# Expert-weight streaming: four-chunk loads for the middle turns, with the weight array regrouped on the host to match the slots

A Trainium2 kernel in raw Bass, reviewed for correctness before it was run.

## The reference

~~~python
import jax, jax.numpy as jnp
from jax import lax
import numpy as np
D_MODEL = 1024
BATCH = 1
SEQ = 256
DEPTH = 1
NORM_EPS = 1e-5
GLA_HEADS = 4
GLA_DK = 128
GLA_DV = 256
GLA_GATE_RANK = 16
GLA_TAU = 16.0
GLA_CHUNK = 64
SWA_Q_HEADS = 16
SWA_KV_HEADS = 2
SWA_GROUP = SWA_Q_HEADS // SWA_KV_HEADS
SWA_HEAD_DIM = 64
SWA_WINDOW = 128
ROPE_THETA = 10000.0
N_EXPERTS = 32
TOP_K = 4
D_FF = D_MODEL
SWIGLU_LIMIT = 7.0
SWIGLU_ALPHA = 1.702
MOE_BLOCK = 256
SPLIT_SIZES = (
    GLA_HEADS * GLA_DK,
    GLA_HEADS * GLA_DK,
    GLA_HEADS * GLA_DV,
    GLA_HEADS * GLA_DV,
    GLA_GATE_RANK,
    SWA_Q_HEADS * SWA_HEAD_DIM,
    SWA_KV_HEADS * SWA_HEAD_DIM,
    SWA_KV_HEADS * SWA_HEAD_DIM,
    D_MODEL,
    D_MODEL,
)
D_IN = sum(SPLIT_SIZES)
kernel_name = "hybrid_gla_swa_sink_moe"
def rms_norm(x, g):
    xf = x.astype(jnp.float32)
    y = xf * lax.rsqrt(jnp.mean(xf * xf, axis=-1, keepdims=True) + NORM_EPS)
    return (y * g.astype(jnp.float32)).astype(x.dtype)
def rope(x, pos):
    half = x.shape[-1] // 2
    inv_freq = ROPE_THETA ** (-jnp.arange(half, dtype=jnp.float32) / half)
    ang = pos.astype(jnp.float32)[:, None] * inv_freq[None, :]
    cos = jnp.cos(ang)[None, :, None, :]
    sin = jnp.sin(ang)[None, :, None, :]
    xf = x.astype(jnp.float32)
    x1, x2 = xf[..., :half], xf[..., half:]
    return jnp.concatenate([x1 * cos - x2 * sin, x2 * cos + x1 * sin], axis=-1).astype(x.dtype)
def gla_chunked(q, k, v, log_g):
    bsz, s, h, dk = q.shape
    dv = v.shape[-1]
    c = GLA_CHUNK
    n = s // c
    def to_chunks(t):
        return t.astype(jnp.float32).reshape(bsz, n, c, h, t.shape[-1]).transpose(1, 0, 3, 2, 4)
    qc = to_chunks(q) * (GLA_DK ** -0.5)
    kc, vc, gc = to_chunks(k), to_chunks(v), to_chunks(log_g)
    causal = jnp.tril(jnp.ones((c, c), dtype=bool))
    def step(state, inp):
        q_c, k_c, v_c, g_c = inp
        b = jnp.cumsum(g_c, axis=-2)
        diff = b[..., :, None, :] - b[..., None, :, :]
        decay = jnp.exp(jnp.where(causal[:, :, None], diff, -jnp.inf))
        scores = jnp.einsum('bhtsd,bhsd->bhts', q_c[..., :, None, :] * decay, k_c)
        o = (jnp.einsum('bhts,bhsv->bhtv', scores, v_c)
             + jnp.einsum('bhtd,bhdv->bhtv', q_c * jnp.exp(b), state))
        b_last = b[..., -1:, :]
        state = (jnp.exp(b_last[..., 0, :])[..., None] * state
                 + jnp.einsum('bhsd,bhsv->bhdv', k_c * jnp.exp(b_last - b), v_c))
        return state, o
    state0 = jnp.zeros((bsz, h, dk, dv), jnp.float32)
    _, o = lax.scan(step, state0, (qc, kc, vc, gc))
    return o.transpose(1, 0, 3, 2, 4).reshape(bsz, s, h, dv)
def swa_with_sinks(q, k, v, sinks):
    bsz, s, _, d = q.shape
    w = SWA_WINDOW
    nb = s // w
    qb = q.reshape(bsz, nb, w, SWA_KV_HEADS, SWA_GROUP, d)
    def band(t):
        tb = t.reshape(bsz, nb, w, SWA_KV_HEADS, d)
        prev = jnp.pad(tb[:, :-1], ((0, 0), (1, 0), (0, 0), (0, 0), (0, 0)))
        return jnp.concatenate([prev, tb], axis=2)
    kband, vband = band(k), band(v)
    scores = jnp.einsum('bnqhgd,bnkhd->bnhgqk', qb, kband).astype(jnp.float32) * (d ** -0.5)
    blk = jnp.arange(nb)[:, None, None]
    q_pos = blk * w + jnp.arange(w)[None, :, None]
    k_pos = (blk - 1) * w + jnp.arange(2 * w)[None, None, :]
    valid = (k_pos >= 0) & (k_pos <= q_pos) & (q_pos - k_pos < w)
    scores = jnp.where(valid[None, :, None, None], scores, -jnp.inf)
    sink = sinks.astype(jnp.float32).reshape(SWA_KV_HEADS, SWA_GROUP)[None, None, :, :, None, None]
    m = jnp.maximum(jnp.max(scores, axis=-1, keepdims=True), sink)
    p = jnp.exp(scores - m)
    denom = jnp.sum(p, axis=-1, keepdims=True) + jnp.exp(sink - m)
    probs = (p / denom).astype(v.dtype)
    out = jnp.einsum('bnhgqk,bnkhd->bnqhgd', probs, vband)
    return out.reshape(bsz, s, SWA_Q_HEADS * d)
def moe_ffn(h, w_router, b_router, w_e1, b_e1, w_e2, b_e2):
    bsz, s, d = h.shape
    t = bsz * s
    hf = h.reshape(t, d)
    logits = (hf @ w_router + b_router).astype(jnp.float32)
    top_v, top_i = lax.top_k(logits, TOP_K)
    gates = jax.nn.softmax(top_v, axis=-1)
    a = t * TOP_K
    flat_e = top_i.reshape(a)
    flat_tok = jnp.repeat(jnp.arange(t, dtype=jnp.int32), TOP_K)
    flat_w = gates.reshape(a)
    order = jnp.argsort(flat_e)
    se, stok, sw = flat_e[order], flat_tok[order], flat_w[order]
    counts = jnp.bincount(flat_e, length=N_EXPERTS)
    padded = ((counts + MOE_BLOCK - 1) // MOE_BLOCK) * MOE_BLOCK
    start = jnp.cumsum(counts) - counts
    pend = jnp.cumsum(padded)
    pstart = pend - padded
    dest = pstart[se] + (jnp.arange(a, dtype=jnp.int32) - start[se])
    n_blocks = -(-a // MOE_BLOCK) + N_EXPERTS
    rows = n_blocks * MOE_BLOCK
    ptok = jnp.zeros((rows,), jnp.int32).at[dest].set(stok)
    pw = jnp.zeros((rows,), jnp.float32).at[dest].set(sw)
    block_e = jnp.minimum(
        jnp.searchsorted(pend, jnp.arange(n_blocks) * MOE_BLOCK, side='right'), N_EXPERTS - 1)
    def expert_block(args):
        tok, e = args
        xb = hf[tok]
        u = xb @ w_e1[e] + b_e1[e]
        x_glu = jnp.minimum(u[..., ::2], SWIGLU_LIMIT)
        x_lin = jnp.clip(u[..., 1::2], -SWIGLU_LIMIT, SWIGLU_LIMIT)
        act = x_glu * jax.nn.sigmoid(SWIGLU_ALPHA * x_glu) * (x_lin + 1.0)
        return act @ w_e2[e] + b_e2[e]
    ys = lax.map(expert_block, (ptok.reshape(n_blocks, MOE_BLOCK), block_e))
    ys = ys.reshape(rows, d) * pw[:, None].astype(ys.dtype)
    y = jax.ops.segment_sum(ys, ptok, num_segments=t)
    return y.reshape(bsz, s, d)
def setup_inputs(seed: int = 0) -> dict:
    key = jax.random.key(seed)
    ks = jax.random.split(key, 20)
    f32 = jnp.float32
    L = DEPTH
    def nrm(k, shape, scale):
        return jax.random.normal(k, shape, f32) * scale
    return {
        "x": nrm(ks[0], (BATCH, SEQ, D_MODEL), 1.0),
        "g_mix": 1.0 + nrm(ks[1], (L, D_MODEL), 0.02),
        "w_in": nrm(ks[2], (L, D_MODEL, D_IN), D_MODEL ** -0.5),
        "b_in": nrm(ks[3], (L, D_IN), 0.02),
        "w_gla_gate": nrm(ks[4], (L, GLA_GATE_RANK, GLA_HEADS * GLA_DK), GLA_GATE_RANK ** -0.5),
        "b_gla_gate": nrm(ks[5], (L, GLA_HEADS * GLA_DK), 0.5),
        "g_gla_head": 1.0 + nrm(ks[6], (L, GLA_DV), 0.02),
        "w_gla_out": nrm(ks[7], (L, GLA_HEADS * GLA_DV, D_MODEL), (GLA_HEADS * GLA_DV) ** -0.5),
        "sinks": nrm(ks[8], (L, SWA_Q_HEADS), 1.0),
        "w_swa_out": nrm(ks[9], (L, SWA_Q_HEADS * SWA_HEAD_DIM, D_MODEL), (SWA_Q_HEADS * SWA_HEAD_DIM) ** -0.5),
        "w_out": nrm(ks[10], (L, D_MODEL, D_MODEL), D_MODEL ** -0.5),
        "g_ffn": 1.0 + nrm(ks[11], (L, D_MODEL), 0.02),
        "w_router": nrm(ks[12], (L, D_MODEL, N_EXPERTS), D_MODEL ** -0.5),
        "b_router": nrm(ks[13], (L, N_EXPERTS), 0.01),
        "w_e1": nrm(ks[14], (L, N_EXPERTS, D_MODEL, 2 * D_FF), D_MODEL ** -0.5),
        "b_e1": nrm(ks[15], (L, N_EXPERTS, 2 * D_FF), 0.01),
        "w_e2": nrm(ks[16], (L, N_EXPERTS, D_FF, D_MODEL), D_FF ** -0.5),
        "b_e2": nrm(ks[17], (L, N_EXPERTS, D_MODEL), 0.01),
        "g_final": 1.0 + nrm(ks[18], (D_MODEL,), 0.02),
    }
def reference(x, g_mix, w_in, b_in, w_gla_gate, b_gla_gate, g_gla_head, w_gla_out, sinks,
              w_swa_out, w_out, g_ffn, w_router, b_router, w_e1, b_e1, w_e2, b_e2, g_final):
    bsz, s, _ = x.shape
    pos = jnp.arange(s, dtype=jnp.int32)
    for l in range(DEPTH):
        h = rms_norm(x, g_mix[l])
        proj = h @ w_in[l] + b_in[l]
        parts = []
        off = 0
        for size in SPLIT_SIZES:
            parts.append(proj[..., off:off + size])
            off += size
        gq, gk, gv, gr, g_lr, sq, sk, sv, gate_a, gate_b = parts
        log_g = jax.nn.log_sigmoid((g_lr @ w_gla_gate[l] + b_gla_gate[l]).astype(jnp.float32)) / GLA_TAU
        o_a = gla_chunked(gq.reshape(bsz, s, GLA_HEADS, GLA_DK),
                          gk.reshape(bsz, s, GLA_HEADS, GLA_DK),
                          gv.reshape(bsz, s, GLA_HEADS, GLA_DV),
                          log_g.reshape(bsz, s, GLA_HEADS, GLA_DK))
        o_a = o_a * lax.rsqrt(jnp.mean(o_a * o_a, axis=-1, keepdims=True) + NORM_EPS) \
            * g_gla_head[l].astype(jnp.float32)
        o_a = o_a.reshape(bsz, s, GLA_HEADS * GLA_DV).astype(x.dtype) * jax.nn.silu(gr)
        y_a = o_a @ w_gla_out[l]
        q = rope(sq.reshape(bsz, s, SWA_Q_HEADS, SWA_HEAD_DIM), pos)
        k = rope(sk.reshape(bsz, s, SWA_KV_HEADS, SWA_HEAD_DIM), pos)
        v = sv.reshape(bsz, s, SWA_KV_HEADS, SWA_HEAD_DIM)
        y_b = swa_with_sinks(q, k, v, sinks[l]) @ w_swa_out[l]
        mixed = jax.nn.sigmoid(gate_a) * y_a + jax.nn.sigmoid(gate_b) * y_b
        x = x + mixed @ w_out[l]
        x = x + moe_ffn(rms_norm(x, g_ffn[l]), w_router[l], b_router[l],
                        w_e1[l], b_e1[l], w_e2[l], b_e2[l])
    return rms_norm(x, g_final)
_drawn_inputs = setup_inputs
def setup_inputs(seed=0):
    import zlib
    import numpy as np
    out = dict(_drawn_inputs(seed))
    spreads = {}
    factors = {'g_gla_head': 3.36, 'sinks': 3.502, 'b_e1': 8.0, 'b_e2': 8.0, 'g_final': 2.907}
    for name, (base, spread) in spreads.items():
        noise = np.random.default_rng([zlib.crc32(name.encode()), seed]).standard_normal(out[name].shape)
        drawn = base * np.exp(spread * noise) if base else spread * noise
        out[name] = __import__('jax').numpy.asarray(drawn.astype(out[name].dtype))
    for name, factor in factors.items():
        out[name] = (out[name] * factor).astype(out[name].dtype)
    return out
~~~

## The kernel before

This version passed the check below.

Parts that the change does not touch are left out, as marked.

~~~python
from contextlib import ExitStack
import numpy as np
import concourse.bass as bass
from concourse import mybir
ALU = mybir.AluOpType
ACT = mybir.ActivationFunctionType
F32 = mybir.dt.float32
F32R = mybir.dt.float32r
BF16 = mybir.dt.bfloat16
U32 = mybir.dt.uint32
I32 = mybir.dt.int32
AX_X = mybir.AxisListType.X
P = 128
D = 1024
SEQ = 256
TT = SEQ // P
KT = D // P
EPS = 1e-5
GH, GDK, GDV = 4, 128, 256
TAU = 16.0
GSCALE = GDK ** -0.5
CLAMP = 38.0
RANK = 16
QH, HD = 16, 64
KVW = 256
HALF = HD // 2
QSCALE = HD ** -0.5
HG = 4
NGRP = QH // HG * TT
NEG = -1e30
NE = 32
TOPK = 4
SLOTS = 64
PASSES = SEQ // SLOTS
LIMIT = 7.0
ALPHA = 1.702
FT = D // P
BW = 512
NSLOT = 16
SLOTW = 2048
RING0 = 10
W_SLOTS = [1, 2, 4, 6, 8]
H_SLOTS = [3, 5, 7, 9]
HTL_SLOT = 0
CHW = 2 * SLOTW
NCHUNK = NSLOT // 2
CH1, CH2 = 4, 2
CH = CH1 + CH2
UNROLL = 4
BY_HALF = 4
AH = BW // 2
F_ORDER = [0, 1, 4, 5, 2, 3, 6, 7]
PLACE = [6, 7, 4, 5, 0, 1, 2, 3, 8, 9, 10, 11]
HELD = len(PLACE)
EARLY = [c for c in range(HELD) if RING0 // 2 <= PLACE[c] < NCHUNK]
MIDDLE = sorted((c for c in range(HELD) if PLACE[c] < RING0 // 2), key=PLACE.__getitem__)
C_HT, C_X, C_SQ, C_FREE = 8, 9, 10, 11
MIDDLE.insert(1, C_SQ)
FREE_AT = 20
def place(n):
    return PLACE[n % HELD]
BLOCKS = ["sq0", "sq1", "skv", "gq", "gk", "gv0", "gv1", "gr0", "gr1", "ga0", "ga1", "gb0", "gb1",
          "glao0", "glao1", "swao0", "swao1", "wo0", "wo1"]
NB = len(BLOCKS)
NU = 2 * NB
KH = KT // 2
GATES_DONE = 2 * (BLOCKS.index("gb1") + 1)
SKVW = KVW + RANK
TOKEN_MAJOR = {"sq0", "sq1", "skv", "gv0", "gv1", "gr0", "gr1", "wo0", "wo1"}
BIAS_ROWS = ["sq0", "sq1", "skv", "gv0", "gv1", "gr0", "gr1"]
NPJ = 3
C_GMIX, C_BQ, C_BK, C_BGA, C_BGB, C_BGATE, C_GFFN, C_BLR = 0, 8, 12, 16, 24, 32, 36, 44
C_EPS = 45
NCV = 46
R_SINK, R_HEAD, R_ROUTER = 0, 16, 272
NROW = 304
T_ID = 0
T_ONE = T_ID + P
T_SWA = T_ONE + P
T_DIAG = T_SWA + SEQ
T_COS = T_DIAG + 32
T_SIN = T_COS + TT * HALF
T_TRI = T_SIN + TT * HALF
T_IOTA = T_TRI + P
T_THR = T_IOTA + SLOTS
T_HOT = T_THR + PASSES
NTAB = T_HOT + NE
def tables():
    t = np.zeros((P, NTAB), np.float32)
    p = np.arange(P)[:, None]
    t[:, T_ID:T_ID + P] = np.eye(P)
    s = np.arange(SEQ)[None, :]
    t[:, T_SWA:T_SWA + SEQ] = np.where((s > p) & (s <= p + P), 0.0, NEG)
    t[:, T_DIAG:T_DIAG + 32] = np.arange(32)[None, :] >= p % 32
    inv = np.float32(10000.0) ** (-np.arange(HALF, dtype=np.float32) / np.float32(HALF))
    for i in range(TT):
        ang = (np.arange(P, dtype=np.float32) + np.float32(P * i))[:, None] * inv[None, :]
        t[:, T_COS + i * HALF:T_COS + (i + 1) * HALF] = np.cos(ang)
        t[:, T_SIN + i * HALF:T_SIN + (i + 1) * HALF] = np.sin(ang)
    t[:, T_TRI:T_TRI + P] = p < np.arange(P)[None, :]
    t[:, T_ONE:T_ONE + P] = 1.0
    t[:, T_IOTA:T_IOTA + SLOTS] = np.arange(SLOTS)[None, :]
    t[:, T_THR:T_THR + PASSES] = np.arange(PASSES)[None, :] * SLOTS
    t[:, T_THR] = -1.0
    t[:, T_HOT:T_HOT + NE] = np.arange(NE)[None, :] == p % NE
    return t
def program(nc, x, wblk, wskv, wgate, cv, rows, brow, tab, wrout, be1, be2, gfin, wexp, out):
    with ExitStack() as ctx:
        def sb(name, shape, dt=F32):
            return ctx.enter_context(nc.sbuf_tensor(name, shape, dt))
        def sem(name):
            return ctx.enter_context(nc.semaphore(name))
        shapes = {"HT": [P, KT, SEQ], "GV": [P, TT, D], "GR": [P, TT, D], "SQ": [P, TT, D], "SQR": [P, TT, D]}
        with ExitStack() as rounded:
            slots_R = [rounded.enter_context(nc.sbuf_tensor(f"slot{n}_R", [P, SLOTW], F32R)) for n in range(NSLOT)]
            HT_R, GV_R, GR_R = [
                rounded.enter_context(nc.sbuf_tensor(name + "_R", shapes[name], F32R)) for name in ("HT", "GV", "GR")]
            rounded.enter_context(nc.sbuf_tensor("not_rounded", [P, 2 * D], F32R))
            SQ_R, SQR_R = [
                rounded.enter_context(nc.sbuf_tensor(name + "_R", shapes[name], F32R)) for name in ("SQ", "SQR")]
        ring = sb("ring", [P, NSLOT * SLOTW])
        EXT = sb("EXT", [P, (HELD - NCHUNK) * CHW])
        EXT0, EXT1, EXT2 = (EXT[:, n * CHW:(n + 1) * CHW] for n in range(3))
        HT = EXT0[:, 0:SLOTW].rearrange("p (k t) -> p k t", k=KT)
        GV = EXT0[:, SLOTW:CHW].rearrange("p (i d) -> p i d", i=TT)
        GR = EXT1[:, 0:SLOTW].rearrange("p (i d) -> p i d", i=TT)
        X = EXT1[:, SLOTW:CHW].rearrange("p (i d) -> p i d", i=TT)
        SQ = EXT2[:, 0:SLOTW].rearrange("p (i d) -> p i d", i=TT)
        SQR = EXT2[:, SLOTW:CHW].rearrange("p (i d) -> p i d", i=TT)
        MX = sb("MX", [P, 4 * D])
        SIG = MX[:, 0:D]
        KVRAW = MX[:, D:D + TT * KVW].rearrange("p (i d) -> p i d", i=TT)
        KD = MX[:, D + TT * KVW:2 * D].rearrange("p (i d) -> p i d", i=TT)
        PTf = MX[:, 2 * D:2 * D + 3 * BW]
        PTG = PTf.rearrange("p (h b t) -> p h b t", h=GH, b=3)
        KTf = MX[:, 2 * D + 3 * BW:4 * D]
        KTT = KTf.rearrange("p (g t) -> p g t", g=2)
        WRT = sb("WRT", [P, KT * NE + P])
        WR = WRT[:, 0:KT * NE].rearrange("p (k e) -> p k e", k=KT)
        TRIB = WRT[:, KT * NE:KT * NE + P].bitcast(BF16).rearrange("p (n t) -> p n t", n=2)
        BRW = sb("BRW", [P, 2, BW])
        CV = sb("CV", [P, NCV])
        ROW = sb("ROW", [P, NROW])
        TAB = sb("TAB", [P, NTAB])
        BE1 = sb("BE1", [3 * NE, 2 * D], BF16)
        SM = sb("SM", [P, 72])
        tail = [RING0 * SLOTW]
        def in_tail(n):
            tail[0] += n
            assert tail[0] <= NSLOT * SLOTW
            return ring[:, tail[0] - n:tail[0]]
        GQT, GKT, B, W0, W1, W2, TMP = [in_tail(GH * SEQ) for _ in range(7)]
        SS = in_tail(2 * HG * SEQ).rearrange("p (b h s) -> p b h s", b=2, h=HG)
        PTS = in_tail(2 * HG * SEQ).rearrange("p (b h s) -> p b h s", b=2, h=HG)
        WG = in_tail(GH * GDK)
        LRT = in_tail(SEQ)
# ... lines 157 to 161 left out
        S_SS, S_VAR, S_SD, S_RS = small(0, 2), small(2, 2), small(4, 2), small(6, 2)
        S_MX = [small(10 + 4 * b, 4) for b in range(2)]
        S_NM = [small(18 + 4 * b, 4) for b in range(2)]
        S_SUM = [small(26 + 4 * b, 4) for b in range(2)]
        S_DS = [small(34 + 4 * b, 4) for b in range(2)]
        S_ES = [small(42 + 4 * b, 4) for b in range(2)]
        S_DEN = [small(50 + 4 * b, 4) for b in range(2)]
        S_RD = [small(58 + 4 * b, 4) for b in range(2)]
        S_GS, S_GVAR, S_GSD, S_GRS = (TAB[:, T_COS + 8 * n:T_COS + 8 * n + 8] for n in range(4))
        S_LR = SM[:, 10:10 + TT * RANK].rearrange("p (i r) -> p i r", i=TT)
        S_V8 = [small(10 + 8 * i, 8) for i in range(TT)]
        S_RP = SM[:, 26:30].bitcast(BF16).rearrange("p (i n) -> p i n", i=TT)
        S_RE = small(30, 2)
        S_NV = [small(32 + i, 1) for i in range(TT)]
        S_ES4 = [small(34 + i, 1) for i in range(TT)]
        S_EG = [small(36 + 4 * i, 4) for i in range(TT)]
        S_GT = [small(44 + 4 * i, 4) for i in range(TT)]
        S_RG = [small(52 + i, 1) for i in range(TT)]
        S_CNT, S_NP, S_CMP = small(54, 1), small(55, 1), small(56, PASSES)
        S_SQ, S_PRE = small(66, 4), small(70, 1)
        DEAD = TAB[:, T_ONE:T_IOTA]
        IDX = [DEAD[:, 608 + 8 * i:616 + 8 * i].bitcast(U32) for i in range(TT)]
        NBI = DEAD[:, 624:625].bitcast(I32)
        RSR, DIAG = SIG[:, 0:SEQ], SIG[:, BW:BW + SEQ]
        def feature(t):
            return t[:].rearrange("p i d -> p (i d)").rearrange("p (k t) -> p k t", k=KT)
        def slot(s, rounded=False):
            return slots_R[s][:] if rounded else ring[:, s * SLOTW:(s + 1) * SLOTW]
        HTL, HTL_R = (slot(HTL_SLOT, r).rearrange("p (k t) -> p k t", k=KT) for r in (False, True))
        qT = feature(SQ)
# ... lines 192 to 197 left out
        RK = WRT[:, 0:TT * 129].rearrange("p (i e) -> p i e", i=TT)
        GT_ = WRT[:, 264:264 + TT * NE].rearrange("p (i e) -> p i e", i=TT)
        AT = DEAD[:, 0:BW]
        OH = AT[:, 0:TT * TOPK * NE].rearrange("p (i k e) -> p i k e", i=TT, k=TOPK)
        OG = OH
        LGP = AT[:, 0:SEQ]
        LG = AT[:, 256:256 + TT * NE].rearrange("p (i e) -> p i e", i=TT)
        BIG = AT[:, 320:320 + TT * NE].rearrange("p (i e) -> p i e", i=TT)
        MK = AT[:, 384:384 + TT * NE // 2].bitcast(BF16).rearrange("p (i e) -> p i e", i=TT)
        SGM = [AT[:, h * AH:(h + 1) * AH] for h in range(2)]
        SELG = AT[:, AH:2 * AH].rearrange("p (i r c) -> p i r c", i=TT, r=2)
        SEL = DEAD[:, BW:BW + SLOTS].bitcast(BF16).rearrange("p (i c) -> p i c", i=TT)
        SELE = DEAD[0:3 * NE, BW + SLOTS:BW + SLOTS + SLOTS // 2].bitcast(BF16)
        END0, END1 = (ring[:, PLACE[c] * CHW:(PLACE[c] + 1) * CHW] for c in range(2))
        GF = END0[:, 0:D]
        XG = END0[:, D:3 * D].rearrange("p (i d) -> p i d", i=TT)
        OUTB = END1[:, 0:2 * D].rearrange("p (i d) -> p i d", i=TT)
# ... lines 215 to 217 left out
        SELT = BRW[:, 0, 0:SEQ]
        GLU = BRW[:, 1, 0:AH]
        LIN = ROW[:, R_HEAD:R_HEAD + AH]
        XP = [MX[:, n * D:(n + 1) * D].bitcast(BF16).rearrange("p (i d) -> p i d", i=TT) for n in range(3)]
        XTf, Y = MX[:, 3 * D:3 * D + BW], MX[:, 3 * D + BW:4 * D]
        XT = XTf.rearrange("p (k c) -> p k c", k=KT)
        REST = [XTf, Y]
        KVf = KVRAW.rearrange("p i d -> p (i d)")
        KDf = KD.rearrange("p i d -> p (i d)")
        MIX = [SIG[:, 0:BW], SIG[:, BW:D], KVf, KDf]
        GB = [PTf[:, 0:BW], PTf[:, BW:D], PTf[:, D:D + BW], KTf]
        PS = ctx.enter_context(nc.psum_tensor("PS", [P, 8, 512], F32))
# ... lines 230 to 264 left out
        top_ready, eg_ready, mask_ready, rank_full, gat_ready, gatT_full, gatT_ready, np_ready = (
            sem("top_ready"), sem("eg_ready"), sem("mask_ready"), sem("rank_full"), sem("gat_ready"), sem("gatT_full"), sem("gatT_ready"), sem("np_ready"))
        slot_in = [sem(f"slot_in{s}") for s in range(HELD)]
        half_in = sem("half_in")
        c3_in, c4_in = sem("c3_in"), sem("c4_in")
        half_used = sem("half_used")
        resid_done, cnt_read = sem("resid_done"), sem("cnt_read")
        chunk_used = sem("chunk_used")
        sel_ready, xg_full, xt_ready = sem("sel_ready"), sem("xg_full"), sem("xt_ready")
        u_read, glu_ready, sgm_ready, act_ready = sem("u_read"), sem("glu_ready"), sem("sgm_ready"), sem("act_ready")
# ... lines 275 to 284 left out
        def w_slot(u):
            return (u - (NU - len(W_SLOTS))) % len(W_SLOTS)
        def w_unit(u, rounded=False):
            return slot(W_SLOTS[w_slot(u)], rounded)[:, 0:unit_width(u)]
        def h_unit(u, rounded=False):
            return slot(H_SLOTS[(u - (NU - len(H_SLOTS))) % len(H_SLOTS)], rounded)[:, 0:unit_width(u)]
        def unit_width(u):
            return KH * (SKVW if BLOCKS[u // 2] == "skv" else BW)
        def split_done(eng, u):
            eng.wait_ge(lo_v, u + 1)
            if u == 0:
                eng.wait_ge(lo_p, 1)
        def landed(eng, u):
            fills = sum(w_slot(n) == w_slot(u) for n in range(u + 1))
            eng.wait_ge(unit_in[w_slot(u)], 16 * fills)
        def slot_of(c):
            s = place(c)
            if s < NCHUNK:
                return s, ring[:, s * CHW:(s + 1) * CHW]
            return s, EXT[:, (s - NCHUNK) * CHW:(s - NCHUNK + 1) * CHW]
        def chunk_in(c):
            return wexp[c // 2, :, (c % 2) * CHW:(c % 2 + 1) * CHW]
        def pair_of(c):
            s, t = place(c), place(c + 1)
            assert t == s + 1
            if s < NCHUNK:
                return s, t, ring[:, s * CHW:(s + 2) * CHW]
            return s, t, EXT[:, (s - NCHUNK) * CHW:(s - NCHUNK + 2) * CHW]
        def multiplied(eng, u):
            if u % 2 == 0:
                eng.wait_ge(first_used, u // 2 + 1)
            else:
                eng.wait_ge(pj_full[u % NPJ], u // NPJ + 1)
        def evacuated(eng, u):
            eng.wait_ge(pj_free[u % NPJ], u // NPJ + 1)
        @block.sync
        def _(sp):
            for i in range(TT):
                sp.dma_start(X[:, i, :], x[i * P:(i + 1) * P, :]).then_inc((x_in, x_in1)[i], 16)
            def bias(n):
                sp.dma_start(BRW[:, n % 2, :], brow[n:n + 1, :].partition_broadcast(P)).then_inc(bias_in[n % 2], 16)
            def first_chunk(c):
                s, dst = slot_of(c)
                if c == 0:
                    sp.wait_ge(gla_o, GH)
                    sp.wait_ge(sw_o, NGRP)
                if c == C_SQ:
                    multiplied(sp, 2 * BLOCKS.index("swao1") + 1)
                elif c in MIDDLE:
                    for n in (2 * s, 2 * s + 1):
                        if n in W_SLOTS:
                            multiplied(sp, NU - len(W_SLOTS) + W_SLOTS.index(n))
                        elif n in H_SLOTS:
                            multiplied(sp, NU - len(H_SLOTS) + H_SLOTS.index(n))
                sp.dma_start(dst, chunk_in(c)).then_inc(slot_in[s], 16)
                if c % CH == CH - 1:
                    sp.sem_inc(half_in, 16)
            early = 0
            for u in range(NU):
# ... lines 344 to 363 left out
                for n in range(2, len(BIAS_ROWS)):
                    last = BLOCKS.index(BIAS_ROWS[n - 2])
                    if u == 2 * last + 7:
                        evacuated(sp, 2 * last)
                        evacuated(sp, 2 * last + 1)
                        bias(n)
                if u >= GATES_DONE + 2 and (u - GATES_DONE) % 2 == 0 and early < len(EARLY):
                    first_chunk(EARLY[early])
                    early += 1
            assert early == len(EARLY)
            def load(c, turn=0):
                s, dst = slot_of(c)
                n = turn * (UNROLL * CH) + c
                sp.wait_ge(chunk_used, n - HELD + 1)
                if n >= NE * CH - 3:
                    half = CHW // 2
                    rest_in = (c3_in, c4_in, half_in)[n - NE * CH + 3]
                    sp.dma_start(dst[:, 0:half], chunk_in(n)[:, 0:half]).then_inc(slot_in[s], 16)
                    sp.dma_start(dst[:, half:CHW], chunk_in(n)[:, half:CHW]).then_inc(rest_in, 16)
                    return
                sp.dma_start(dst, chunk_in(n)).then_inc(slot_in[s], 16)
                if c % (UNROLL * CH) == UNROLL * CH - 3:
                    sp.sem_inc(c3_in, 16)
                elif c % (UNROLL * CH) == UNROLL * CH - 2:
                    sp.sem_inc(c4_in, 16)
                if c % CH == CH - 1:
                    sp.sem_inc(half_in, 16)
            def load_pair(turn, p0, c):
                even, odd, dst = pair_of(c)
                sp.wait_ge(chunk_used, turn * (UNROLL * CH) + c + 1 - HELD + 1)
                sp.dma_start(dst, wexp[p0 + c // 2]).then_inc(slot_in[even], 16)
                sp.sem_inc(slot_in[odd], 16)
                if c == UNROLL * CH - 4:
                    sp.sem_inc(c3_in, 16)
                elif c == UNROLL * CH - 2:
                    sp.sem_inc(c4_in, 16)
                if c % CH == CH - 2:
                    sp.sem_inc(half_in, 16)
            def load_body(turn, p0):
                for c in range(0, UNROLL * CH, 2):
                    load_pair(turn, p0, c)
            for c in MIDDLE:
                first_chunk(c)
            sp.wait_ge(lgp_full, 1)
            first_chunk(C_HT)
            sp.wait_ge(resid_done, 1)
            sp.wait_ge(ssq1, 2 * TT)
            sp.wait_ge(xp3, 2 * TT)
            first_chunk(C_X)
            def refill_by_half(n):
                s, dst = slot_of(n + HELD)
                src = chunk_in(n + HELD)
                half = CHW // 2
                sp.wait_ge(half_used, n + 1)
                sp.dma_start(dst[:, 0:half], src[:, 0:half]).then_inc(slot_in[s], 16)
                sp.wait_ge(chunk_used, n + 1)
                sp.dma_start(dst[:, half:CHW], src[:, half:CHW]).then_inc(slot_in[s], 16)
            for n in range(BY_HALF):
                refill_by_half(n)
            for n in range(HELD + BY_HALF, 2 * UNROLL * CH - HELD):
                load(n)
            for c in range(HELD, 2 * HELD, 2):
                load_pair(1, UNROLL * CH // 2, c)
            last = NE // UNROLL - 1
            with sp.Fori(2, last) as i:
                load_body(i, i * (UNROLL * CH // 2))
            for c in range(0, UNROLL * CH - CH, 2):
                load_pair(last, last * (UNROLL * CH // 2), c)
            for c in range(UNROLL * CH - CH, UNROLL * CH):
                load(c, last)
            sp.wait_ge(np_ready, 1)
            passes = sp.value_load(NBI[0:1, 0:1], min_val=1, max_val=PASSES)
            with sp.If(passes > 1):
                sp.wait_ge(c3_in, 16 * (NE // UNROLL))
                sp.wait_ge(c4_in, 16 * (NE // UNROLL))
                sp.wait_ge(half_in, 16 * NE)
                with sp.Fori(1, passes) as b:
                    with sp.Fori(0, NE // UNROLL) as i:
                        load_body(b * (NE // UNROLL) + i, i * (UNROLL * CH // 2))
            sp.wait_ge(y_ready, passes * NE)
            sp.dma_start(GF, gfin.partition_broadcast(P)).then_inc(gfin_in, 16)
            for i in range(TT):
                sp.wait_ge(out_ready, i + 1)
                sp.dma_start(out[i * P:(i + 1) * P, BW:D], OUTB[:, i, BW:D]).then_inc(out_done, 16)
                if i == 0:
                    sp.wait_ge(out_a, 1)
                    sp.dma_start(out[0:P, 0:BW], OUTB[:, 0, 0:BW]).then_inc(out_done, 16)
            sp.wait_ge(out_done, 2 * 16 * TT)
        @block.gpsimd
        def _(pool):
            nc.gpsimd.memset(PTG[:], 0.0).then_inc(gla_zero, 1)
            pool.wait_ge(hi_ready, 1)
            half = unit_width(0) // 2
            nc.gpsimd.tensor_tensor(w_unit(0, True)[:, half:2 * half], w_unit(0)[:, half:2 * half],
                                    h_unit(0, True)[:, half:2 * half].bitcast(F32), ALU.subtract).then_inc(lo_p, 1)
            pool.wait_ge(row_in, 48)
            def gr_finish(u):
                n, m = (u - 14) // 2, u % 2
                part = GR[:, m, n * BW:(n + 1) * BW]
                pool.wait_ge(gr_sig, u - 13)
# ... lines 464 to 491 left out
        def _(pe):
# ... lines 493 to 514 left out
            def dense(i, hooks={}):
# ... lines 516 to 520 left out
                for kh in range(2):
# ... lines 522 to 524 left out
                    if name[:2] == "wo":
                        pe.wait_ge(mix_lo, 2 * (kh + 1))
                    def chain(dst, left, right):
                        for k in range(KH):
                            for a, b in ((0, 0), (1, 0), (0, 1)):
                                last = mm(dst, left(k, a), right(k, b), start=(kh == 0 and k == 0 and a + b == 0 and first),
                                          stop=(kh == 1 and k == KH - 1 and b == 1), skip_group_check=True)
                        return last
                    for half in range(2):
# ... lines 534 to 558 left out
            def first_block():
                banks = [pj_bank(), pj_bank()]
                terms = ((0, 0, 0), (0, 1, 0), (1, 0, 0), (0, 0, 1), (1, 1, 0), (1, 0, 1))
                for u, a, b in terms:
# ... lines 563 to 567 left out
                    for k in range(KH):
                        if k % 2 == 0 and a + b == 0:
                            pe.wait_ge(ht_hi, 2 * u + k // 2 + 1)
                        elif k % 2 == 0 and a:
                            pe.wait_ge(ht_ready, 2 * u + k // 2 + 1)
                        for half in range(2):
                            last = mm(bk(banks[half]), HT2[a][:, KH * u + k, half * P:(half + 1) * P],
                                      w[:, k * BW:(k + 1) * BW], start=(u + a + b + k == 0),
                                      stop=(u == 1 and b == 1 and k == KH - 1), skip_group_check=True)
                            if b == 1 and k == KH - 1 and (u or half):
                                last.then_inc(pj_full[banks[half]] if u else first_used, 1)
            first_block()
# ... lines 580 to 604 left out
            def scores(n):
# ... lines 606 to 613 left out
                for hh in range(HG):
                    h = HG * g4 + hh
                    p0 = (h % 2) * HD
                    last = mm(PS[:, 4 + hh % 2, (hh // 2) * SEQ:(hh // 2) * SEQ + ns],
                              qT[p0:p0 + HD, h // 2, i * P:(i + 1) * P],
                              KTT[p0:p0 + HD, h // (QH // 2), 0:ns], start=True, stop=True)
                last.then_inc(sw_s, 1)
            def probs_t(n):
# ... lines 622 to 659 left out
            def gla_scores():
# ... lines 661 to 663 left out
                for h in range(GH):
                    w0, w1, w2 = (w[:, h * SEQ:(h + 1) * SEQ] for w in (W0, W1, W2))
                    gq, gk = GQT[:, h * SEQ:(h + 1) * SEQ], GKT[:, h * SEQ:(h + 1) * SEQ]
                    mm(PS[:, 4 + h, 0:P], w0[:, 0:P], w0[:, P:SEQ], start=True, stop=True)
                    for i in range(TT):
                        c = P + i * P
                        t0 = i * P
                        mm(PS[0:64, 4 + h, c:c + 64], w1[:, t0:t0 + 64], w1[:, t0 + 64:t0 + 128], start=True, stop=True)
                        for q in range(2):
                            s0 = t0 + 64 * q
                            mm(PS[64 * q:64 * q + 32, 4 + h, c + 64:c + 96], w2[:, s0:s0 + 32], w2[:, s0 + 32:s0 + 64],
                               start=True, stop=True)
                        for q in range(4):
# ... lines 677 to 701 left out
            def new_x_t(n, tiles=range(TT)):
                for i in tiles:
                    evacuated(pe, 2 * (NB - 2 + n) + i)
                    for k in range(KH * n, KH * (n + 1)):
                        q = 2 * (k % 2) + i
                        last = nc.tensor.transpose(PS[:, 4 + k // 2, q * P:(q + 1) * P], X[:, i, k * P:(k + 1) * P], ident)
                        if i == TT - 1 and k % 2 == 1:
                            last.then_inc(xnT_full, 1)
            def part_logits(n):
# ... lines 711 to 784 left out
            FIRST = 0
            HALVED = [place(n) for n in range(BY_HALF)]
            def chunk(turn, n):
                s, data = slot_of(n)
                per_turn = UNROLL * CH // HELD
                halves = 1 if s in HALVED and not (turn is FIRST and n < HELD) else 0
                pe.wait_ge(slot_in[s], 16 * (turn * per_turn + n // HELD + 1 + halves))
                return data
            def final_chunk(turns, n):
                s, data = slot_of(n)
                per_turn = UNROLL * CH // HELD
                assert n // HELD + 1 == per_turn
                pe.wait_ge(slot_in[s], 16 * per_turn * turns + 16 * (s in HALVED))
                return data
            def first_product(w, c, halfway=None, early=False):
                for kk in range(4):
                    if halfway and kk == 2:
                        halfway()
                    k = 4 * (c % 2) + kk
                    last = both_halves(4 + c // 2, XT[:, k, :], w[:, kk * D:(kk + 1) * D], False, k == KT - 1)
                    if early and kk == 1:
                        last.then_inc(half_used, 1)
                return last
            def expert_start(turn, j):
                e = turn * UNROLL + j
                pe.wait_ge(sele_ready, e + 1)
                pe.wait_ge(selT_a, e + 1)
                pe.wait_ge(selT_b, e + 1)
                if not (turn is FIRST and j == 0):
                    pe.wait_ge(xt_ready, e + 1)
                for h in range(2):
                    both_halves(4 + h, SELE, BE1[:, h * D:(h + 1) * D], True, False)
                if turn is FIRST and j == 0:
                    pe.wait_ge(xt_ready, 1)
                early = turn is FIRST and j == 0
                last = first_product(chunk(turn, j * CH + 0), 0, early=early)
                pe.wait_ge(y_ready, e + 1)
                for g in range(2):
                    last = mm(PS[g * SLOTS:(g + 1) * SLOTS, 6, :], SELE, BE2[:, g, :], start=True, stop=False)
                last.then_inc(chunk_used, 1)
                scatter(0)
                first_product(chunk(turn, j * CH + 1), 1, early=early).then_inc(chunk_used, 1)
                scatter(1).then_inc(scattered, 1)
                first_product(chunk(turn, j * CH + 2), 2, early=early).then_inc(chunk_used, 1)
                pe.wait_ge(act_ready, 2 * e + 2)
                activation_t(0)
# ... lines 831 to 834 left out
            def expert_end(done, weights, successor=True, halves=None, early=False):
# ... lines 836 to 838 left out
                w = weights(3)
                first_product(w, 3, (lambda: pe.wait_ge(c3_in, halves)) if halves is not None else None, early).then_inc(chunk_used, 1)
                w = weights(CH1)
                pe.wait_ge(at_ready[0], done)
# ... lines 843 to 847 left out
                if halves is not None:
                    pe.wait_ge(c4_in, halves)
                second(w, range(2, 4)).then_inc(chunk_used, 1)
                if successor:
                    pe.wait_ge(selT_a, done + 1)
# ... lines 853 to 857 left out
                if not successor:
                    last.then_inc(xg_full, 1)
                pe.wait_ge(half_in, 16 * done)
                second(w, range(6, FT)).then_inc(chunk_used, 1)
            def turn_of(turn):
                for j in range(UNROLL):
                    expert_start(turn, j)
# ... lines 865 to 882 left out
        def _(act):
# ... lines 884 to 917 left out
            fn(LRT[0:RANK, :], PS[0:RANK, 3, 0:SEQ], ACT.Copy).then_inc(lr_ready, 1)
            def feature_major(i, dst, c, func):
                for half in range(2):
                    u = 2 * i + half
# ... lines 922 to 982 left out
            for n in range(NGRP + 1):
# ... lines 984 to 994 left out
                if n >= 5:
                    gr_sigmoid(n + 9)
            def high_t(dst, full, done):
                for a in range(4):
                    act.wait_ge(full, a + 1)
                    fn(dst[:, 2 * a:2 * a + 2, :], PS[:, 4 + a, :].rearrange("p (k t) -> p k t", k=2), ACT.Copy).then_inc(done, 1)
            act.wait_ge(gr_ready, 3)
            act.wait_ge(gr_last, 1)
# ... lines 1003 to 1096 left out
        def _(dve):
# ... lines 1098 to 1135 left out
            rest(3)
            def bias_part(part, dst, raw, base, done):
                places = [dst[(base + n) % 3 * NE:((base + n) % 3 + 1) * NE] for n in range(3)]
                if part == 2:
# ... lines 1140 to 1147 left out
            def biases2(part):
                dve.wait_ge(be_in, 32)
                bias_part(part, BE2, BE2R, 1, be2_ready)
            def token_major(u, dst, w, done=None):
                i = u // 2
                n = BIAS_ROWS.index(BLOCKS[i])
# ... lines 1154 to 1160 left out
            sin = TAB[:, T_SIN:T_SIN + TT * HALF].rearrange("p (i d) -> p i d", i=TT)
            def rotate(src, dst, n, i, done):
                t1 = SIG[:, 0:n * HALF].rearrange("p (h d) -> p h d", h=n)
                t2 = SIG[:, BW:BW + n * HALF].rearrange("p (h d) -> p h d", h=n)
# ... lines 1165 to 1172 left out
                link(v.tensor_tensor(t2, src[:, :, 0, :], s, ALU.mult))
                for d in dst:
                    last = v.tensor_tensor(d[:, :, 1, :], t1, t2, ALU.add)
                last.then_inc(done, 1)
# ... lines 1177 to 1295 left out
            DECAY_SLOTS = [2, 3, 5, 7]
            for n in range(NGRP + 2):
                u = 10 + n
                evac = u % 2 == 1 and u < 18
                if evac:
                    dst, c = (GV, (u - 10) // 2 * BW) if u < 14 else (GR, (u - 14) // 2 * BW)
                    token_major(u - 1, dst[:, 0, c:c + BW], BW)
                if n == NGRP + 1:
                    gr_finish()
                if n < NGRP:
                    swa_mask(n)
                if evac:
                    token_major(u, dst[:, 1, c:c + BW], BW)
                rest(n + 13)
                if n < NGRP:
# ... lines 1311 to 1488 left out
            passes = dve.value_load(NBI[0:1, 0:1], min_val=1, max_val=PASSES)
            with dve.Fori(0, passes) as b:
                with dve.Fori(0, NE) as e:
                    done = b * NE + e
                    dve.wait_ge(chunk_used, done * CH + 1)
                    v.tensor_tensor(SEL, iota, spread(RK[:, :, bass.ds(done + 1, 1)]), ALU.is_equal).then_inc(sel_ready, 1)
                    v.tensor_tensor(SELG, iota2, spread2(RK[:, :, bass.ds(done, 1)]), ALU.is_equal).then_inc(selg_raw, 1)
# ... lines 1496 to 1498 left out
                    for h in range(2):
                        n = done * 2 + h + 1
                        dve.wait_ge(chunk_used, done * CH + 2 * (h + 1))
                        dve.wait_ge(act_ready, n)
                        v.tensor_scalar(GLU, PS[:, 4 + h, 0:AH], LIMIT, None, ALU.min).then_inc(glu_ready, 1)
# ... lines 1504 to 1519 left out
                    v.tensor_tensor(XT, scale_bank(4), XT, ALU.mult).then_inc(xt_ready, 1)
                    dve.wait_ge(chunk_used, done * CH + CH)
                    v.tensor_copy(Y, bk(6)).then_inc(y_ready, 1)
            dve.wait_ge(gfin_in, 16)
# ... lines 1524 to 1537 left out
def kernel(**inputs):
    import concourse.bacc as bacc
    from concourse.bass_utils import run_bass_kernel_spmd
    f = {k: np.asarray(a) for k, a in inputs.items()}
    x = f["x"].reshape(SEQ, D)
    w_in, b_in = f["w_in"][0], f["b_in"][0]
    at = {}
# ... lines 1545 to 1549 left out
    def units(w):
        return w.reshape(2, KH, P, -1).transpose(0, 2, 1, 3).reshape(2, P, -1)
    def columns(name):
        if name[:2] in ("gl", "sw", "wo"):
# ... lines 1554 to 1558 left out
    def feature_columns(a):
        return a.reshape(-1, P).T
    s0 = at["sk"]
    lr0 = at["lr"]
    cv = np.zeros((P, NCV), np.float32)
    for c, a in ((C_GMIX, f["g_mix"][0]), (C_BQ, b_in[at["gq"]:at["gq"] + 512]), (C_BK, b_in[at["gk"]:at["gk"] + 512]),
                 (C_BGA, b_in[at["ga"]:at["ga"] + D]), (C_BGB, b_in[at["gb"]:at["gb"] + D]),
                 (C_BGATE, f["b_gla_gate"][0]), (C_GFFN, f["g_ffn"][0])):
        cv[:, c:c + a.size // P] = feature_columns(a)
    cv[:, C_EPS] = EPS
    brow = np.zeros((len(BIAS_ROWS), BW), np.float32)
    for n, name in enumerate(BIAS_ROWS):
        if name == "skv":
            brow[n, 0:KVW] = b_in[s0:s0 + KVW]
            brow[n, KVW:SKVW] = b_in[lr0:lr0 + RANK]
        else:
            c = at[name[:2]] + int(name[2]) * BW
            brow[n] = b_in[c:c + BW]
    sinks = f["sinks"][0].reshape(QH // HG, 2, 2).transpose(0, 2, 1).reshape(-1)
    rows = np.concatenate([sinks, f["g_gla_head"][0], f["b_router"][0]])[None, :]
    w1 = f["w_e1"][0].reshape(NE, 2, 4, P, 2, 2, AH, 2).transpose(0, 5, 1, 3, 2, 4, 7, 6).reshape(NE, CH1, P, CHW)
    w2 = f["w_e2"][0].reshape(NE, FT, P, D)[:, F_ORDER].reshape(NE, CH2, 4, P, D).transpose(0, 1, 3, 2, 4).reshape(NE, CH2, P, CHW)
    arrays = {
        "x": x,
        "wblk": np.concatenate([units(columns(n)) for n in BLOCKS if n != "skv"]),
        "wskv": units(np.concatenate([w_in[:, s0:s0 + KVW], w_in[:, lr0:lr0 + RANK]], axis=1)),
        "wgate": f["w_gla_gate"][0],
        "cv": cv,
        "rows": rows,
        "brow": brow,
        "tab": tables(),
        "wrout": f["w_router"][0].reshape(KT, P, NE).transpose(1, 0, 2),
        "be1": f["b_e1"][0].reshape(NE, 2, 2, AH, 2).transpose(0, 2, 1, 4, 3).reshape(NE, 2 * D),
        "be2": f["b_e2"][0],
        "gfin": f["g_final"][None, :],
        "wexp": np.concatenate([w1, w2], axis=1).reshape(NE * CH // 2, 2, P, CHW).transpose(0, 2, 1, 3).reshape(-1, P, 2 * CHW),
    }
    arrays = {k: np.ascontiguousarray(a) for k, a in arrays.items()}
    nc = bacc.Bacc("TRN2", target_bir_lowering=False, num_devices=1, dynamic_dma_scratch_size=1024)
    args = [nc.dram_tensor(k, a.shape, F32, kind="ExternalInput").ap() for k, a in arrays.items()]
    out = nc.dram_tensor("out", (SEQ, D), F32, kind="ExternalOutput").ap()
    program(nc, *args, out)
    res = run_bass_kernel_spmd(nc, [arrays], core_ids=[0])
    return res.results[0]["out"].reshape(1, SEQ, D)
~~~

## The change

The expert weights move from HBM into twelve held chunk slots. This version loads four neighbouring slots with one 8 MiB DMA in the steady-state turns, where the previous version loaded two slots with 4 MiB. The host stores `wexp` in groups of four chunks, ordered inside each group by the slot each chunk goes to, so a group is one contiguous row per partition on both sides. Single-chunk and pair loads stay at the start and in the last two turns, where shorter transfers give the TensorEngine data sooner, and they index the new layout through `place(c) % 4`.

~~~diff
--- before.py
+++ after.py
@@ -302,15 +302,23 @@
             if s < NCHUNK:
                 return s, ring[:, s * CHW:(s + 1) * CHW]
             return s, EXT[:, (s - NCHUNK) * CHW:(s - NCHUNK + 1) * CHW]
         def chunk_in(c):
-            return wexp[c // 2, :, (c % 2) * CHW:(c % 2 + 1) * CHW]
+            n = place(c) % 4
+            return wexp[c // 4, :, n * CHW:(n + 1) * CHW]
         def pair_of(c):
             s, t = place(c), place(c + 1)
             assert t == s + 1
             if s < NCHUNK:
                 return s, t, ring[:, s * CHW:(s + 2) * CHW]
             return s, t, EXT[:, (s - NCHUNK) * CHW:(s - NCHUNK + 2) * CHW]
+        def four_of(c):
+            four = sorted(place(n) for n in range(c, c + 4))
+            s = four[0]
+            assert c % 4 == 0 and s % 4 == 0 and four[3] == s + 3
+            if s < NCHUNK:
+                return ring[:, s * CHW:(s + 4) * CHW]
+            return EXT[:, (s - NCHUNK) * CHW:(s - NCHUNK + 4) * CHW]
         def multiplied(eng, u):
             if u % 2 == 0:
                 eng.wait_ge(first_used, u // 2 + 1)
             else:
@@ -387,22 +395,35 @@
                 elif c % (UNROLL * CH) == UNROLL * CH - 2:
                     sp.sem_inc(c4_in, 16)
                 if c % CH == CH - 1:
                     sp.sem_inc(half_in, 16)
-            def load_pair(turn, p0, c):
+            def load_pair(turn, q0, c):
                 even, odd, dst = pair_of(c)
+                n = place(c) % 4
                 sp.wait_ge(chunk_used, turn * (UNROLL * CH) + c + 1 - HELD + 1)
-                sp.dma_start(dst, wexp[p0 + c // 2]).then_inc(slot_in[even], 16)
+                sp.dma_start(dst, wexp[q0 + c // 4, :, n * CHW:(n + 2) * CHW]).then_inc(slot_in[even], 16)
                 sp.sem_inc(slot_in[odd], 16)
                 if c == UNROLL * CH - 4:
                     sp.sem_inc(c3_in, 16)
                 elif c == UNROLL * CH - 2:
                     sp.sem_inc(c4_in, 16)
                 if c % CH == CH - 2:
                     sp.sem_inc(half_in, 16)
-            def load_body(turn, p0):
-                for c in range(0, UNROLL * CH, 2):
-                    load_pair(turn, p0, c)
+            def load_four(turn, q0, c):
+                dst = four_of(c)
+                sp.wait_ge(chunk_used, turn * (UNROLL * CH) + c + 3 - HELD + 1)
+                sp.dma_start(dst, wexp[q0 + c // 4]).then_inc(slot_in[place(c)], 16)
+                for n in range(c + 1, c + 4):
+                    sp.sem_inc(slot_in[place(n)], 16)
+                if c == UNROLL * CH - 4:
+                    sp.sem_inc(c3_in, 16)
+                    sp.sem_inc(c4_in, 16)
+                for n in range(c, c + 4):
+                    if n % CH == CH - 1:
+                        sp.sem_inc(half_in, 16)
+            def load_body(turn, q0):
+                for c in range(0, UNROLL * CH, 4):
+                    load_four(turn, q0, c)
             for c in MIDDLE:
                 first_chunk(c)
             sp.wait_ge(lgp_full, 1)
             first_chunk(C_HT)
@@ -422,14 +443,19 @@
                 refill_by_half(n)
             for n in range(HELD + BY_HALF, 2 * UNROLL * CH - HELD):
                 load(n)
             for c in range(HELD, 2 * HELD, 2):
-                load_pair(1, UNROLL * CH // 2, c)
+                load_pair(1, UNROLL * CH // 4, c)
             last = NE // UNROLL - 1
-            with sp.Fori(2, last) as i:
-                load_body(i, i * (UNROLL * CH // 2))
-            for c in range(0, UNROLL * CH - CH, 2):
-                load_pair(last, last * (UNROLL * CH // 2), c)
+            for c in range(0, HELD, 2):
+                load_pair(2, 2 * (UNROLL * CH // 4), c)
+            for c in range(HELD, UNROLL * CH, 4):
+                load_four(2, 2 * (UNROLL * CH // 4), c)
+            with sp.Fori(3, last - 1) as i:
+                load_body(i, i * (UNROLL * CH // 4))
+            for turn in (last - 1, last):
+                for c in range(0, UNROLL * CH - CH * (turn == last), 2):
+                    load_pair(turn, turn * (UNROLL * CH // 4), c)
             for c in range(UNROLL * CH - CH, UNROLL * CH):
                 load(c, last)
             sp.wait_ge(np_ready, 1)
             passes = sp.value_load(NBI[0:1, 0:1], min_val=1, max_val=PASSES)
@@ -438,9 +464,9 @@
                 sp.wait_ge(c4_in, 16 * (NE // UNROLL))
                 sp.wait_ge(half_in, 16 * NE)
                 with sp.Fori(1, passes) as b:
                     with sp.Fori(0, NE // UNROLL) as i:
-                        load_body(b * (NE // UNROLL) + i, i * (UNROLL * CH // 2))
+                        load_body(b * (NE // UNROLL) + i, i * (UNROLL * CH // 4))
             sp.wait_ge(y_ready, passes * NE)
             sp.dma_start(GF, gfin.partition_broadcast(P)).then_inc(gfin_in, 16)
             for i in range(TT):
                 sp.wait_ge(out_ready, i + 1)
@@ -1577,8 +1603,10 @@
     sinks = f["sinks"][0].reshape(QH // HG, 2, 2).transpose(0, 2, 1).reshape(-1)
     rows = np.concatenate([sinks, f["g_gla_head"][0], f["b_router"][0]])[None, :]
     w1 = f["w_e1"][0].reshape(NE, 2, 4, P, 2, 2, AH, 2).transpose(0, 5, 1, 3, 2, 4, 7, 6).reshape(NE, CH1, P, CHW)
     w2 = f["w_e2"][0].reshape(NE, FT, P, D)[:, F_ORDER].reshape(NE, CH2, 4, P, D).transpose(0, 1, 3, 2, 4).reshape(NE, CH2, P, CHW)
+    wexp = np.concatenate([w1, w2], axis=1).reshape(NE * CH // HELD, HELD, P, CHW)[:, np.argsort([4 * (c // 4) + PLACE[c] % 4 for c in range(HELD)])]
+    wexp = wexp.reshape(NE * CH // 4, 4, P, CHW).transpose(0, 2, 1, 3).reshape(-1, P, 4 * CHW)
     arrays = {
         "x": x,
         "wblk": np.concatenate([units(columns(n)) for n in BLOCKS if n != "skv"]),
         "wskv": units(np.concatenate([w_in[:, s0:s0 + KVW], w_in[:, lr0:lr0 + RANK]], axis=1)),
@@ -1590,9 +1618,9 @@
         "wrout": f["w_router"][0].reshape(KT, P, NE).transpose(1, 0, 2),
         "be1": f["b_e1"][0].reshape(NE, 2, 2, AH, 2).transpose(0, 2, 1, 4, 3).reshape(NE, 2 * D),
         "be2": f["b_e2"][0],
         "gfin": f["g_final"][None, :],
-        "wexp": np.concatenate([w1, w2], axis=1).reshape(NE * CH // 2, 2, P, CHW).transpose(0, 2, 1, 3).reshape(-1, P, 2 * CHW),
+        "wexp": wexp,
     }
     arrays = {k: np.ascontiguousarray(a) for k, a in arrays.items()}
     nc = bacc.Bacc("TRN2", target_bir_lowering=False, num_devices=1, dynamic_dma_scratch_size=1024)
     args = [nc.dram_tensor(k, a.shape, F32, kind="ExternalInput").ap() for k, a in arrays.items()]
~~~

## The check

The check is the build for the chip, then a run in the instruction-level simulator with its race detector on. The run must end, and the outputs must be finite and agree with the reference within bounds. The ways it can end:

A. it passes
B. a data race: two accesses to the same memory (SBUF, PSUM or DRAM) that nothing orders, a PSUM bank conflict among them
C. a semaphore race: a wait that different increments can meet, or an increment or clear that is not ordered with a wait and can change what the wait sees
D. deadlock or hang: instructions wait on each other for ever, whether the build finds the cycle, the simulator stops, or the run times out
E. NaN or inf turns up in an output or on the way
F. wrong values: finite, but they differ from the reference by more than the check allows
G. a read of memory that was never written or still holds another tile's data, or an access out of bounds
H. the build refuses the kernel: no space, an operand or instruction that the hardware rules do not allow, or a check of the builder such as low-precision accumulation
I. the chip stops the program with an error

## The review, before the run

**Host layout against device index.** The key list is `[2,3,0,1,4,...,11]`, and its argsort is the same list. Position 0 of the first group therefore holds chunk 2 and position 2 holds chunk 0. `chunk_in(0)` has `place(0) % 4 = 2` and reads column block 2, which is chunk 0. `chunk_in(2)` has place 4 and reads block 0, which is chunk 2. Groups 4..7 and 8..11 are in identity order. Twelve is a multiple of four, so `c // 4` stays right for every c. The shape is (48, 128, 16384).

**Destinations.** `four_of` sorts the places to [4..7], [0..3] and [8..11], so every assert holds. The last case is the whole of `EXT`, whose width is exactly four chunks. In `load_pair`, c=0 reads blocks 2..3 into slots 6,7, and c=2 reads blocks 0..1 into slots 4,5. Both match.

**Coverage.**
- Single loads, some by halves, cover chunks 0..35.
- Pairs cover 36..59.
- Fours cover 60..71, then turns 3..5 (72..143).
- Pairs cover 144..167 and 168..185, then single loads cover 186..191.

Nothing is skipped or loaded twice. In the loop `q0 + c // 4` reaches 35, and in further passes it reaches 47 of 48.

**Overwriting a slot in use.** `load_four` waits for `turn * (UNROLL * CH) + c + 3 - HELD + 1`. For turn 2, c=12 that is 52, so chunks 48..51, the previous holders of slots 4..7, are all consumed. `chunk_used` rises once per chunk in order.

**Reading before landing (least trusted).** Only `slot_in[place(c)]` is raised by the DMA. The other three are raised at once by `sp.sem_inc(slot_in[place(n)], 16)`, before any data has landed. This is safe only if the TensorEngine waits for chunk c before c+1..c+3.
- `expert_start` takes 0,1,2 and `expert_end` takes 3, then 4, then 5, so the order is strict across experts.
- Group 4..7 straddles experts. Its DMA is gated by `weights(CH1)` of the first expert, ahead of chunks 0 and 1 of the next.
- Group 20..23 is gated by chunk 20, the third chunk of expert j=3, before chunk 21.

The old pair scheme used the same principle and passed.

**Mixed increments on one semaphore.** Slot 4 goes from DMA increments to `sem_inc` and back. Every new increment follows the `chunk_used` wait, which follows the TensorEngine's wait on the previous value. No two fills of one slot are outstanding together. Each slot still gets two fills per turn, as `per_turn` expects. The extra one for `HALVED` slots is unchanged.

**`c3_in`, `c4_in`, `half_in`.** Each turn gives one, one and four. In fours, `half_in` rises for n=5,11,17,23. In turn 2 the pairs give it at c=4 and 10 and the fours at 17 and 23. `c3_in` and `c4_in` both rise at c=20. Turn 7 still raises them from the half DMAs. Totals are 8, 8 and 32 times 16, as the waits before further passes require.

**Deadlock.** A four-chunk load waits for the oldest four of twelve held chunks, so eight later ones are already issued. The TensorEngine can always consume those four. The `half_in` increment for a group follows its DMA directly.

**DMA size.** A row is now 16384 fp32, exactly 64 KiB. The Trainium skill's DMA page places the descriptor trouble at rows longer than 64 KiB with no fitting divisor. This row halves evenly if it must be cut. With 128 partitions, all 16 engines share the load and descriptor counts are tiny.

**End of kernel.** `GF`, `XG` and `OUTB` alias slots 6 and 7. Their last single-pass fills are still chunks 180 and 181, and the `GF` load still waits for `y_ready`.

**Numerics.** The arithmetic is unchanged.

The remaining doubt is a builder rule on 64 KiB rows, or the detector's view of the three early increments.

A 0.89, B 0.03, C 0.02, D 0.01, E 0.005, F 0.015, G 0.005, H 0.02, I 0.005

Forecast: A

## The result

The version passed the check. It also gave the right result on a Trainium2 chip.

## An earlier try

An earlier version of this change failed with a data race:

~~~text
RaceCondition: Single-core race (core 0)
READ(ring) without proper synchronization with prior op WRITE(ring) that updates slot_in4 to 112, but this READ only waited on slot_in4 >= 96. The prior op is SDMA packets on HWDGE queue of SP (qSPDynamicHW) engines 0,1,2,3,4,5,6,7,8,9,10,11,12,13,14,15 (#105 on engine 0).
Prior Instruction I-284 :  SP DMACopy wait:S[chunk_used]>=52 out=[dt.float32@ring_set+16384:[[32768, 128], [1, 16384]]] in=[dt.float32@wexp_set+31457280:[[16384, 128], [1, 16384]]] queue=qSPDynamicHW mode=Copy oob_is_err=True cce_op=AluOpType.bypass single_packet=False ant_dge_precooked=True  update:S[slot_in4]+=16
Current Instruction I-3472 :  PE Matmult wait:S[slot_in6]>=R[PE_tmp_3469] out=[dt.float32@PS_set+2048:[[4096, 64], [1, 512]]] in=[dt.float32@ring_set+24576:[[32768, 128], [1, 512]], dt.float32@MX_set+3072:[[4096, 128], [1, 64]]] start_tensor_calc=False stop_tensor_calc=False tile_size=(128, 64) tile_position=(0, 0) 
~~~

From that version to this one:

~~~diff
--- before.py
+++ after.py
@@ -310,20 +310,20 @@
             assert t == s + 1
             if s < NCHUNK:
                 return s, t, ring[:, s * CHW:(s + 2) * CHW]
             return s, t, EXT[:, (s - NCHUNK) * CHW:(s - NCHUNK + 2) * CHW]
         def four_of(c):
             four = sorted(place(n) for n in range(c, c + 4))
             s = four[0]
             assert c % 4 == 0 and s % 4 == 0 and four[3] == s + 3
             if s < NCHUNK:
-                return four, ring[:, s * CHW:(s + 4) * CHW]
-            return four, EXT[:, (s - NCHUNK) * CHW:(s - NCHUNK + 4) * CHW]
+                return ring[:, s * CHW:(s + 4) * CHW]
+            return EXT[:, (s - NCHUNK) * CHW:(s - NCHUNK + 4) * CHW]
         def multiplied(eng, u):
             if u % 2 == 0:
                 eng.wait_ge(first_used, u // 2 + 1)
             else:
                 eng.wait_ge(pj_full[u % NPJ], u // NPJ + 1)
         def evacuated(eng, u):
             eng.wait_ge(pj_free[u % NPJ], u // NPJ + 1)
         @block.sync
         def _(sp):
@@ -403,23 +403,23 @@
                 sp.dma_start(dst, wexp[q0 + c // 4, :, n * CHW:(n + 2) * CHW]).then_inc(slot_in[even], 16)
                 sp.sem_inc(slot_in[odd], 16)
                 if c == UNROLL * CH - 4:
                     sp.sem_inc(c3_in, 16)
                 elif c == UNROLL * CH - 2:
                     sp.sem_inc(c4_in, 16)
                 if c % CH == CH - 2:
                     sp.sem_inc(half_in, 16)
             def load_four(turn, q0, c):
-                four, dst = four_of(c)
+                dst = four_of(c)
                 sp.wait_ge(chunk_used, turn * (UNROLL * CH) + c + 3 - HELD + 1)
-                sp.dma_start(dst, wexp[q0 + c // 4]).then_inc(slot_in[four[0]], 16)
-                for s in four[1:]:
-                    sp.sem_inc(slot_in[s], 16)
+                sp.dma_start(dst, wexp[q0 + c // 4]).then_inc(slot_in[place(c)], 16)
+                for n in range(c + 1, c + 4):
+                    sp.sem_inc(slot_in[place(n)], 16)
                 if c == UNROLL * CH - 4:
                     sp.sem_inc(c3_in, 16)
                     sp.sem_inc(c4_in, 16)
                 for n in range(c, c + 4):
                     if n % CH == CH - 1:
                         sp.sem_inc(half_in, 16)
             def load_body(turn, q0):
                 for c in range(0, UNROLL * CH, 4):
                     load_four(turn, q0, c)
~~~

## Which parts matter

Each of these was run through the same check:

- the change without its part at lines 306 to 306 (from `return wexp[c // 2, :, (c % 2) * CHW:(c % 2 + 1) * CHW]`) of the kernel before: was refused by the build ("IndexError: index 93 for dimension 0 is out of range [0, 48) for [48, 128, 16384]. Note bass does not support negative indexing. /   line 327, in program: @block.sync /   line 458, in _: load(c, last)")

## Why

**The early increments.** This is the riskiest place, and the earlier try decides it. `load_four` moves four chunks with one DMA, but only one semaphore rises when the data lands: `.then_inc(slot_in[place(c)], 16)`. The other three rise through `sp.sem_inc(slot_in[place(n)], 16)` without waiting for the data. That holds only if the TensorEngine's first wait on the group is the one tied to the DMA. It then reads chunks c+1 to c+3 later in its own program order.

The TensorEngine takes chunks in number order: `chunk(turn, j * CH + 0)`, then 1 and 2, then `weights(3)`, `weights(CH1)` and the last one. Place order differs from it in one of the three groups of a twelve-chunk round only, since `PLACE` begins `[6, 7, 4, 5, ...`. The earlier try put the DMA's increment on `slot_in[four[0]]`, the lowest slot. For groups in slots 0..3 and 8..11 that is also the first chunk's slot. For the group in slots 4..7 it is slot 4, which holds the third chunk.

The race report fits this count. The write is from `wexp` offset 31457280, which is group 15 (15 × 128 × 16384), so chunks 60..63. It waits for `chunk_used` 52, which is turn 2 with c=12, the first four-chunk load issued. The read starts at ring column 24576, slot 6, chunk 60, behind `slot_in6` alone. `slot_in4` reaches 112 at chunk 62: fills 2, 14, 26, 38, 50 and 62, with chunk 14 counted twice because it was loaded in halves. The reader had only the 96 from chunk 50. With `place(c)`, chunk 60's own wait carries the DMA's increment.

**The end-of-chunk semaphores.** `half_in`, `c3_in` and `c4_in` also rise early. Their data is covered because every group is gated by its first chunk: chunk 5 by chunk 4, chunk 11 by 8, chunk 17 by 16 and chunk 23 by 20.

**Reuse of the slots.** `sp.wait_ge(chunk_used, turn * (UNROLL * CH) + c + 3 - HELD + 1)` covers the fourth chunk of the group. Using c instead of c + 3 would let the DMA overwrite three chunks not yet consumed (not run).

**Layout and index.** The host order puts chunk c of a group at block `place(c) % 4`, and `chunk_in` and `load_pair` use the same expression. The run without the new `chunk_in` body shows that the two must change together: `load(c, last)` with chunk 186 asks for index 93 of 48. That refusal comes from the range alone. The earlier chunks loaded through the old index, 0..35, were in range and would have fetched the wrong weights. Using `c % 4` in place of `place(c) % 4` would stay in range and swap chunks 0 with 2 and 1 with 3 (not run).

**Not settled.** Nothing shown says whether the check's inputs ever take `sp.If(passes > 1)`, so the four-chunk loads of further passes may be argued from code only. No timing is shown, so any gain from larger transfers is open.

## On a chip

This version also gave the right result on a Trainium2 chip, so the 64 KiB rows and the single completion count worked there. The Trainium skill's page "DMA: Bandwidth & Descriptors" supports the gating: only the full 16 means all the data has landed. One correct run does not prove every timing, and no speed is shown.

## The review in hindsight

The forecast was right. The deciding step was the paragraph on reading before landing. It said that only `slot_in[place(c)]` is raised by the DMA, and that this "is safe only if the TensorEngine waits for chunk c before c+1..c+3". It then walked the order through `expert_start` and `expert_end`, including the two awkward groups, 4..7 and 20..23. The earlier try kept that order but raised a different semaphore with the DMA, so it broke the premise of the same argument; the review named the right place as least trusted.

One thing was left implicit. The review did not point out that the lowest slot of a group and its first chunk differ only for the group in slots 4..7, which is the one case where the choice between those two semaphores matters. The layout check was sound: it worked the permutation out and matched it with both readers.

## What to carry to other kernels

When one DMA fills several buffers, only one semaphore carries its completion and the others are raised early, check that every reader is ordered after that completion, by its own wait on that one for this fill or through one that follows from it, before it touches any of the buffers. Choose that semaphore by the order of consumption, not by address, and test the choice on a group where the two orders differ. When a host array is regrouped, recompute every index into it: an old index may stay in range for most of the loads and be refused only at the last ones.
